# A change to a kernel

A Trainium2 kernel in raw Bass. Each change is traced through the code before it is run; then its result is given, and at the end why.

## The inputs

From the reference program:

~~~python
D_MODEL = 1024
BATCH = 1
SEQ = 2048
DEPTH = 1
D_MIX = D_MODEL
D_LRU = D_MIX // 2
D_HY = D_MIX - D_LRU
LRU_HEADS = 8
LRU_HEAD_DIM = D_LRU // LRU_HEADS
LRU_CONV = 4
LRU_C = 8.0
HY_ORDER = 2
HY_CONV = 3
HY_BANDS = 16
HY_EMB = 2 * HY_BANDS + 1
HY_FFN = 64
HY_FAST_DECAY_PCT = 0.3
HY_SLOW_DECAY_PCT = 1.5
HY_DECAY_TARGET = 1e-2
D_IN = 2 * D_LRU + (HY_ORDER + 1) * D_HY
N_GROUPS = 4
EXPERTS_PER_GROUP = 8
N_EXPERTS = N_GROUPS * EXPERTS_PER_GROUP
TOP_K = 2
D_EXPERT = D_MODEL // 2
MOE_BLOCK = 128
EPS = 1e-6
kernel_name = "hybrid_lru_hyena_hmoe_encoder"
~~~

The reference program's inputs, by name, type and shape:

~~~text
x: float32 [1, 2048, 1024]
norm_mix_g: float32 [1, 1024]
w_in: float32 [1, 1024, 2560]
lru_conv_w: float32 [1, 4, 512]
lru_conv_b: float32 [1, 512]
lru_wr_f: float32 [1, 8, 64, 64]
lru_br_f: float32 [1, 512]
lru_wi_f: float32 [1, 8, 64, 64]
lru_bi_f: float32 [1, 512]
lru_lambda_f: float32 [1, 512]
lru_wr_b: float32 [1, 8, 64, 64]
lru_br_b: float32 [1, 512]
lru_wi_b: float32 [1, 8, 64, 64]
lru_bi_b: float32 [1, 512]
lru_lambda_b: float32 [1, 512]
hy_conv_w: float32 [1, 3, 1536]
hy_conv_b: float32 [1, 1536]
hy_filt_w1: float32 [1, 33, 64]
hy_filt_b1: float32 [1, 64]
hy_filt_freq1: float32 [1, 64]
hy_filt_w2: float32 [1, 64, 64]
hy_filt_b2: float32 [1, 64]
hy_filt_freq2: float32 [1, 64]
hy_filt_w3: float32 [1, 64, 2048]
hy_skip: float32 [1, 2, 512]
grp_norm_lru_g: float32 [1, 512]
grp_norm_hy_g: float32 [1, 512]
w_out: float32 [1, 1024, 1024]
norm_ffn_g: float32 [1, 1024]
router_group_w: float32 [1, 1024, 4]
router_group_b: float32 [1, 4]
router_expert_w: float32 [1, 1024, 32]
router_expert_b: float32 [1, 32]
exp_w1: float32 [1, 32, 1024, 512]
exp_w3: float32 [1, 32, 1024, 512]
exp_w2: float32 [1, 32, 512, 1024]
norm_final_g: float32 [1024]
~~~

## The kernel

This version passes the check below. Parts that the changes do not touch are left out, as marked.

~~~python
import math
from contextlib import ExitStack
import numpy as np
import concourse.bass as bass
from concourse import mybir
from concourse.bass import ds
P = 128
SEQ, D = 2048, 1024
CH = 512
KC = D // P
CT = CH // P
NCHUNK = SEQ // 512
EPS = 1e-6
N = 2 * SEQ
R = 64
# ... lines 16 to 23 left out
IDX_COLS = LEAD + N_BLOCKS + 2
# ... lines 25 to 29 left out
    def __init__(self, eng, sem, base=0):
        self.eng, self.sem, self.base, self.n = eng, sem, base, 0
# ... lines 32 to 35 left out
BASE = 16
# ... lines 37 to 53 left out
def load_and_norm(nc, dram, hT, ident):
# ... lines 55 to 59 left out
    with ExitStack() as ctx:
        sb = lambda name, shape, dt=F32: ctx.enter_context(nc.sbuf_tensor(name, shape, dt))
        sem = PhaseSemaphores(nc, ctx)
# ... lines 63 to 68 left out
        tp = [[ctx.enter_context(nc.psum_tensor(f"tp{s}{b}", [P, 512], F32)) for b in range(2)] for s in range(2)]
        feats, w1, w2 = sb("feats", [33, SEQ]), sb("w1", [33, P]), sb("w2", [P, P])
        vec = sb("vec", [P, 4])
        arg, rnd, z1, zz = sb("arg", [P, SEQ]), sb("rnd", [P, SEQ]), sb("zf1", [P, SEQ]), sb("zz1", [P, SEQ])
        flat = [ctx.enter_context(nc.psum_tensor(f"flat{n}", [P, 512], F32)) for n in range(4)]
        par_in, w2_zero, mlp_mm, arg_ready, mlp_sin, zz_out = (sem(n) for n in ("mlp_in", "w2_zero", "mlp_mm", "arg_ready", "mlp_sin", "zz_out"))
        N_PAR = 13
        x_in = [sem(f"x_in{g}") for g in range(GROUPS)]
        gain_in, ident_in = sem("gain_in"), sem("ident_in")
        squares, steps, rstd_ready = sem("squares"), sem("n_steps"), sem("rstd_ready")
# ... lines 79 to 83 left out
        def _(sp):
            load = lambda dst, src: sp.dma_start(dst, src).then_inc(par_in, 16)
# ... lines 86 to 98 left out
            sp.dma_start(dram["ZZ"], zz[:, :]).then_inc(zz_out, 16)
# ... lines 100 to 104 left out
        def _(act):
# ... lines 106 to 115 left out
            act.activation(zz[0:R, :], arg[0:R, :], ACT.Sin).then_inc(mlp_sin, 1)
            act.activation(zz[R:P, 1:SEQ][:, ::-1], arg[R:P, 1:SEQ], ACT.Sin).then_inc(mlp_sin, 1)
            act.wait_ge(ms_ready, BASE + 1)
            act.activation(rstd[:, :], rstd[:, :], ACT.Sqrt).then_inc(rstd_ready, 1)
            with act.Fori(0, NT // 2) as it:
                for s in range(2):
                    i = it * 2 + s
                    act.wait_ge(tp_ready, BASE + i + 1)
                    for b in range(2):
                        last = act.activation(hT[:, 4 * b:4 * b + 4, ds(i * P, P)],
                                              tp[s][b].rearrange("p (k t) -> p k t", k=4), ACT.Copy)
                    last.then_inc(evacuated, 1)
        @block.vector
        def _(dve):
            step = Steps(dve, steps)
            def reduce_range(b, f):
                for n in range(4):
                    last = dve.tensor_scalar(arg[:, n * 512:(n + 1) * 512], flat[n][:, :], vec[:, b:b + 1], vec[:, f:f + 1], ALU.add, ALU.mult)
                step(last)
                step(dve.tensor_scalar(rnd[:, :], arg[:, :], 1.0 / (2 * math.pi), MAGIC, ALU.mult, ALU.add))
                step(dve.tensor_scalar(rnd[:, :], rnd[:, :], MAGIC, None, ALU.subtract))
                for part in (C1, C2, C3):
                    step(dve.scalar_tensor_tensor(out=arg[:, :], in0=rnd[:, :], scalar=-part, in1=arg[:, :], op0=ALU.mult, op1=ALU.add))
                dve.tensor_scalar(arg[:, :], arg[:, :], 3.1415925, -3.1415925, ALU.min, ALU.max).then_inc(arg_ready, 1)
            dve.memset(zz[R:P, 0:1], 0.0)
            dve.wait_ge(par_in, BASE + 16 * N_PAR)
# ... lines 142 to 147 left out
            step(dve.tensor_scalar(ssq[:, :], ssq[:, :], 1.0 / D, EPS, ALU.mult, ALU.add))
# ... lines 149 to 152 left out
            with dve.Fori(0, NT // 2) as it:
                for s in range(2):
                    i = it * 2 + s
                    dve.wait_ge(evacuated, BASE + i + 1)
                    dve.scalar_tensor_tensor(out=xn[:, s, :], in0=X[:, ds(i, 1), :].rearrange("p a d -> p (a d)"),
                                             scalar=rstd[:, ds(i, 1)], in1=gain[:, :],
                                             op0=ALU.mult, op1=ALU.mult).then_inc(xn_ready, 1)
        @block.tensor
        def _(pe):
            pe.wait_ge(par_in, BASE + 16 * N_PAR)
            for n in range(4):
                last = pe.matmul(flat[n][:, :], w1[:, :], feats[:, n * 512:(n + 1) * 512], start=True, stop=True)
            last.then_inc(mlp_mm, 1)
            pe.wait_ge(mlp_sin, BASE + 1)
            for n in range(4):
                last = pe.matmul(flat[n][:, :], w2[:, :], z1[:, n * 512:(n + 1) * 512], start=True, stop=True)
            last.then_inc(mlp_mm, 1)
            pe.wait_ge(ident_in, BASE + 16)
            with pe.Fori(0, NT // 2) as it:
                for s in range(2):
# ... lines 173 to 175 left out
                    for k in range(KC):
                        last = pe.transpose(tp[s][k // 4][:, (k % 4) * P:(k % 4 + 1) * P],
                                            xn[:, s, k * P:(k + 1) * P], ident[:, :])
                    last.then_inc(tp_ready, 1)
Q_CONV_W, Q_CONV_B, Q_BR, Q_BI, Q_LAM = 0, 4, (5, 7), (6, 8), (9, 10)
Q_HW, Q_HB, Q_GA, N_Q = 11, 20, 23, 25
def project_and_lru(nc, dram, hT, ident):
    with ExitStack() as ctx:
        sb = lambda name, shape, dt=F32: ctx.enter_context(nc.sbuf_tensor(name, shape, dt))
        sem = PhaseSemaphores(nc, ctx)
        W = sb("W", [P, 4, KC, P])
        xraw = sb("xraw", [P, 2 + SEQ + 1])
        xc = sb("xc", [P, SEQ])
# ... lines 189 to 192 left out
        I = [sb("If", [P, SEQ]), sb("Ib", [P, SEQ])]
        Q = [sb("Qf", [P, SEQ]), sb("Qb", [P, SEQ])]
        G = I[0]
        WG = sb("WG", [P, 4, P])
        prow = sb("prow", [P, P])
        zero = sb("zero", [P, 256])
        PT = sb("PT", [P, N_Q, CT])
        par = sb("par", [P, N_Q])
        sp8 = sb("sp8", [P, 6, 8])
        pj = [ctx.enter_context(nc.psum_tensor(f"pj{n}", [P, 512], F32)) for n in range(4)]
        tp = [ctx.enter_context(nc.psum_tensor(f"tr{n}", [P, 512], F32)) for n in range(4)]
        w_in = [sem(f"w_in{k}") for k in range(5)]
        par_in, zeroed, pt_t, pt_ready, lam_exp = sem("par_in"), sem("zeroed"), sem("pt_t"), sem("pt_ready"), sem("lam_exp")
        wg_in, mm_done, evac, par_ready = sem("wg_in"), sem("mm_done"), sem("evac"), sem("par_ready")
# ... lines 207 to 210 left out
        steps, if_free, lam_ready = sem("p_steps"), sem("p_act"), sem("lam_ready")
        w_v = dram["w_in"].rearrange("o (k p) n -> p (o k) n", p=P)
        USES = 9
# ... lines 214 to 216 left out
        L_out = [dram["L"][w] for w in range(3)]
        FILLED = SEQ * 2 + LEAD * P
        FILL = (N_SLOTS - FILLED) // CT
        block = sem.begin()
        @block.sync
        def _(sp):
            rows = [("lru_conv_w", Q_CONV_W), ("lru_conv_b", Q_CONV_B), ("lru_br_f", 5), ("lru_bi_f", 6),
                    ("lru_br_b", 7), ("lru_bi_b", 8), ("lru_lambda_f", 9), ("lru_lambda_b", 10),
                    ("hy_conv_w", Q_HW), ("hy_conv_b", Q_HB), ("grp_norm_lru_g", Q_GA), ("grp_norm_hy_g", Q_GA + 1)]
            sp.wait_ge(zeroed, BASE + 1)
            for name, q in rows:
                a = dram[name]
                v = a.rearrange("o j (r p) -> (o j r) p", p=P) if len(a.shape) == 3 else a.rearrange("o (r p) -> (o r) p", p=P)
                sp.dma_start(prow[q * CT:q * CT + v.shape[0], :], v).then_inc(par_in, 16)
            def load_w(k, c):
                _, col, slot, _ = tiles[k]
                sp.dma_start(W[:, slot, :, :], w_v[:, :, ds(c * P + col, P)]).then_inc(w_in[k], 16)
            def load_gates(c):
                for g, name in enumerate(gates):
                    for h in range(2):
                        src = dram[name].rearrange("o h i j -> (o h) i j")[ds(c * 2 + h, 1), :, :]
                        sp.dma_start(WG[R * h:R * h + R, g, R * h:R * h + R], src.rearrange("a i j -> (a i) j")).then_inc(wg_in, 16)
            def mm_of(c, use):
                sp.wait_ge(mm_done, BASE + c * (4 * USES) + 4 * (use + 1))
                sp.sem_inc(sp_passed, 1)
            def store_tiles(c, which):
                sp.wait_ge(tr_evac, BASE + c * 12 + 4 * (which + 1) + 4)
                sp.sem_inc(sp_passed, 1)
                sp.dma_start(L_out[which][:, :, ds(c * P, P)], tst[:, :, :]).then_inc(tst_out, 16)
# ... lines 246 to 248 left out
            def fill(c):
                rows = dram["YB"][ds(c * FILL + FILLED, FILL), :]
                sp.dma_start(rows.rearrange("(p b) (a n) -> p (b a) n", p=P, n=256),
                             zero[:, :].unsqueeze(1).broadcast_to([P, FILL // P * 4, 256])).then_inc(filled, 16)
            def iteration(c, more):
                mm_of(c, U_X)
                load_w(3, c)
                fill(c)
# ... lines 257 to 260 left out
                    load_gates(c + 1)
                    mm_of(c, U_X1)
                    load_w(2, c + 1)
                store_tiles(c, 0)
                if more:
                    mm_of(c, U_X2)
                    load_w(0, c + 1)
                store_tiles(c, 1)
                if more:
                    mm_of(c, U_G)
                    load_w(4, c + 1)
                store_tiles(c, 2)
                sp.wait_ge(y_ready, BASE + c + 1)
                sp.dma_start(dram["YT"][:, :, ds(c, 1), :].rearrange("t p c n -> p t (c n)"),
                             T[1].rearrange("p (t n) -> p t n", n=P)).then_inc(y_out, 16)
            with sp.Fori(0, CT - 1) as c:
                iteration(c, True)
            iteration(CT - 1, False)
            sp.wait_ge(tst_out, BASE + 16 * 3 * CT)
            sp.wait_ge(y_out, BASE + 16 * CT)
            sp.wait_ge(filled, BASE + 16 * CT)
# ... lines 282 to 289 stand in the diff
            pe.transpose(tp[0][:, 0:P], prow[:, :], ident[:, :]).then_inc(pt_t, 1)
            pe.wait_ge(pt_ready, BASE + 1)
            def fill(c, use, lhs, rhs, n_k, need=None):
                for n in range(NCHUNK):
                    pe.wait_ge(evac, BASE + c * (4 * USES) + 4 * use + n + 1)
# ... lines 295 to 300 stand in the diff
                fill(c, use, lambda j: W[:, slot, j, :], lambda j, n: hT[:, j, n * 512:(n + 1) * 512], KC)
            def transposes(c, which, slot):
                pe.wait_ge(hc_ready, BASE + c * 3 + which + 1)
                v = hc[:, slot, :].rearrange("p (q l) -> p l q", l=NT)
                for b in range(4):
                    pe.wait_ge(tr_evac, BASE + c * 12 + 4 * which + b + 1)
# ... lines 307 to 319 stand in the diff
                transposes(c, 1, 1)
                project(c, 4)
                transposes(c, 2, 0)
        @block.scalar
        def _(act):
            act.wait_ge(pt_ready, BASE + 1)
            act.activation(sp8[:, 0, :], sp8[:, 0, :], ACT.Exp, scale=-1.0).then_inc(lam_exp, 1)
            act.sem_inc(evac, 4)
            act.sem_inc(tr_evac, 4)
            act.wait_ge(lam_ready, BASE + 1)
            def evacuate(c, use, out, func=ACT.Copy, bias=None):
                for n in range(NCHUNK):
                    act.wait_ge(mm_done, BASE + c * (4 * USES) + 4 * use + n + 1)
                    if bias is None:
                        ins = act.activation(out(n), pj[n][:, :], func)
                    else:
                        ins = act.activation(out(n), pj[n][:, :], func, bias=bias)
                    ins.then_inc(evac, 1)
            def evacuate_transposes(c, which):
                act.wait_ge(tst_out, BASE + c * 48 + 16 * which)
                for b in range(4):
                    act.wait_ge(tr_done, BASE + c * 12 + 4 * which + b + 1)
                    act.activation(tst[:, 4 * b:4 * b + 4, :], tp[b].rearrange("p (t n) -> p t n", n=P), ACT.Copy).then_inc(tr_evac, 1)
            with act.Fori(0, CT) as c:
# ... lines 344 to 353 left out
                for d in range(2):
                    act.wait_ge(evac, BASE + c * (4 * USES) + 4 * (U_R[d] + 1) + 4)
# ... lines 356 to 369 left out
        def _(dve):
            step = Steps(dve, steps)
# ... lines 372 to 374 left out
            step(dve.tensor_copy(PT[:, :, :].rearrange("p q c -> p (q c)"), tp[0][:, 0:N_Q * CT]))
# ... lines 376 to 378 left out
            dve.tensor_tensor(sp8[:, 0, :], sp8[:, 1, :], sp8[:, 2, :], ALU.add).then_inc(pt_ready, 1)
            dve.wait_ge(lam_exp, BASE + 1)
            step(dve.tensor_scalar(sp8[:, 2, :], sp8[:, 0, :], 2.0, None, ALU.add))
# ... lines 382 to 385 left out
            for odd in range(15, 0, -2):
                step(dve.tensor_tensor(sp8[:, 4, :], sp8[:, 4, :], sp8[:, 3, :], ALU.mult))
                step(dve.tensor_scalar(sp8[:, 4, :], sp8[:, 4, :], 1.0 / odd, None, ALU.add))
            step(dve.tensor_tensor(sp8[:, 4, :], sp8[:, 4, :], sp8[:, 2, :], ALU.mult))
            step(dve.scalar_tensor_tensor(out=sp8[:, 4, :], in0=sp8[:, 4, :], scalar=2.0, in1=sp8[:, 1, :], op0=ALU.mult, op1=ALU.add))
# ... lines 391 to 393 left out
            def conv(step, out, raw, taps, q_w, stride, q_b, done):
                step(dve.tensor_scalar(out, raw[:, 0:SEQ], par[:, q_w:q_w + 1], par[:, q_b:q_b + 1], ALU.mult, ALU.add))
                for j in range(1, taps):
                    q = q_w + j * stride
                    ins = dve.scalar_tensor_tensor(out=out, in0=raw[:, j:j + SEQ], scalar=par[:, q:q + 1], in1=out,
                                                   op0=ALU.mult, op1=ALU.add)
# ... lines 400 to 402 left out
            with dve.Fori(0, CT) as c:
                step = Steps(dve, steps, c * PER_C + 27)
                dve.wait_ge(hc_ready, BASE + c * 3)
                dve.tensor_copy(par[:, :], PT[:, :, ds(c, 1)].rearrange("p q c -> p (q c)")).then_inc(par_ready, 1)
                dve.wait_ge(par_ready, BASE + c + 1)
                def hyena_conv(which, slot, use):
                    dve.wait_ge(evac, BASE + c * (4 * USES) + 4 * (use + 1) + 4)
                    dve.wait_ge(tr_done, BASE + c * 12 + (4 if which == 2 else 0))
                    conv(step, hc[:, slot, :], hraw[:, slot, :], 3, Q_HW + which, 3, Q_HB + which, hc_ready)
                def lru(d):
                    step(dve.reciprocal(Q[d][:, :], Q[d][:, :]))
                    step(dve.tensor_tensor(I[d][:, :], I[d][:, :], xc[:, :], ALU.mult))
# ... lines 415 to 417 left out
                    step(dve.tensor_scalar(Q[d][:, :], Q[d][:, :], 2.0, -1.0, ALU.mult, ALU.add))
                    o = slice(None, None, -1) if d else slice(None)
                    step(dve.tensor_tensor_scan(T[d][:, o], Q[d][:, o], I[d][:, o], 0.0, ALU.mult, ALU.add))
                dve.wait_ge(evac, BASE + c * (4 * USES) + 8)
                conv(step, xc[:, :], xraw, 4, Q_CONV_W, 1, Q_CONV_B, xc_ready)
                hyena_conv(0, 0, U_V)
                for d in range(2):
                    dve.wait_ge(tanh_ready, BASE + c * 2 + d + 1)
                    dve.tensor_scalar(Q[d][:, :], T[d][:, :], 1.0, None, ALU.add).then_inc(q1_ready, 1)
                dve.wait_ge(xc_ready, BASE + c + 1)
                dve.wait_ge(q1_ready, BASE + c * 2 + 2)
                lru(0)
                dve.sem_inc(if_free, 1)
                hyena_conv(1, 1, U_X1)
                lru(1)
                step(dve.tensor_tensor(T[0][:, :], T[0][:, :], T[1][:, :], ALU.add))
                hyena_conv(2, 0, U_X2)
                dve.wait_ge(evac, BASE + c * (4 * USES) + 4 * (U_G + 1) + 4)
                dve.tensor_tensor(T[1].rearrange("p (l q) -> p q l", q=P), T[0].rearrange("p (q l) -> p q l", l=NT),
                                  G.rearrange("p (q l) -> p q l", l=NT), ALU.mult).then_inc(y_ready, 1)
                n_steps = step.n
            assert n_steps == PER_C, n_steps
def filters(nc, dram, invn, cur):
    L = R // 2
    with ExitStack() as ctx:
        sb = lambda name, shape, dt=F32: ctx.enter_context(nc.sbuf_tensor(name, shape, dt))
        sem = PhaseSemaphores(nc, ctx)
        w3 = sb("w3", [P, 2, 512])
# ... lines 446 to 453 stand in the diff
        ka = sb("ka", [P, 2, 2, 512])
        kst = sb("kst", [P, 2, 2, 2, 512])
# ... lines 456 to 466 stand in the diff
            load = lambda dst, src: sp.dma_start(dst, src).then_inc(par_in, 16)
            load(zz[:, :], dram["ZZ"])
            for h in range(2):
                load(w3[R * h:R * h + R, :, :], dram["hy_filt_w3"].rearrange("o i (d r c) -> (o i) d r c", d=2, r=2)[:, h])
            load(fa[:, :], dram["fa_filter"])
            with sp.Fori(0, L // 4) as it:
                for s in range(4):
                    sp.wait_ge(k_ready, BASE + it * 8 + 2 * s - 6)
                    sp.dma_start(dec[:, s, :], dram["decay"][:, ds(it * 4 + s, 1), :].rearrange("p a c -> p (a c)")).then_inc(dec_in[s], 16)
                sp.dma_start(cur[:, ds(it * 2, 2), :], dram["L"][0][:, ds(it * 2, 2), :]).then_inc(cur_in, 16)
            sp.wait_ge(cur_in, BASE + 16 * (L // 4))
# ... lines 478 to 564 stand in the diff
            dve.reciprocal(invn[:, :, :], acc[:, :, :]).then_inc(inv_ready, 1)
def conv_forward(nc, dram, o, cur, skip, stage):
    with ExitStack() as ctx:
        sb = lambda name, shape, dt=F32: ctx.enter_context(nc.sbuf_tensor(f"{name}_{o}", shape, dt))
        sem = PhaseSemaphores(nc, ctx, f"_a{o}")
        fa = sb("faz", [P, 2, P])
        pa = [[ctx.enter_context(nc.psum_tensor(f"za_{o}_{s}{h}", [P, 512], F32)) for h in range(2)] for s in range(4)]
        fa_in, skip_in, mm, evac, stored = sem("fa_in"), sem("skip_in"), sem("mm"), sem("evac"), sem("stored")
        block = sem.begin()
        @block.sync
        def _(sp):
            sp.dma_start(fa[:, :, :], dram["fa_signal"]).then_inc(fa_in, 16)
            sp.dma_start(skip[:, :], dram["hy_skip"].rearrange("a o c -> (a o) c")[o].partition_broadcast(P)).then_inc(skip_in, 16)
        @block.tensor
        def _(pe):
            pe.wait_ge(fa_in, BASE + 16)
            with pe.Fori(0, NT // 4) as it:
                for s in range(4):
                    for h in range(2):
                        pe.wait_ge(evac, BASE + it * 8 + 2 * s + h - 7)
                        pe.matmul(pa[s][h][:, :], fa[:, h, :], cur[:, ds(it * 4 + s, 1), :].rearrange("p a c -> p (a c)"),
                                  start=True, stop=True).then_inc(mm, 1)
        @block.scalar
        def _(act):
            with act.Fori(0, NT // 4) as it:
                for s in range(4):
                    for h in range(2):
                        act.wait_ge(mm, BASE + it * 8 + 2 * s + h + 1)
                        act.activation(stage[:, h, ds(it * 4 + s, 1), :].rearrange("p a c -> p (a c)"), pa[s][h][:, :], ACT.Copy).then_inc(evac, 1)
                act.wait_ge(evac, BASE + it * 8 + 8)
                four = lambda a: a[:, :, ds(it * 4, 4), :].rearrange("p h l c -> p h (l c)")
# ... lines 596 to 598 left out
        def _(pool):
            pool.wait_ge(skip_in, BASE + 16)
            with pool.Fori(0, NT) as t:
                pool.wait_ge(mm, BASE + t * 2 + 2)
                tile = cur[:, ds(t, 1), :].rearrange("p a c -> p (a c)")
                pool.tensor_tensor(tile, tile, skip[:, :], ALU.mult)
def conv_blocks(nc, dram, o, gate):
    with ExitStack() as ctx:
        sb = lambda name, shape, dt=F32: ctx.enter_context(nc.sbuf_tensor(f"{name}_{o}", shape, dt))
        sem = PhaseSemaphores(nc, ctx, f"_b{o}")
# ... lines 609 to 621 left out
        def _(sp):
            with sp.Fori(0, HALF // 4) as it:
                for s in range(4):
                    j = it * 4 + s
                    sp.wait_ge(inv, BASE + it * 4 + s - 3)
                    sp.dma_start(mats[:, s, :, :], dram["mats"][ds(j, 1)].rearrange("a p m n -> (a p) m n")).then_inc(landed[s], 16)
                    for dst, src in ((zin, SA), (kin, KA)):
                        sp.dma_start(dst[:, s, :], src[ds(j, 1)].rearrange("a n c -> (a n) c")).then_inc(landed[s], 16)
                sp.dma_start(gate[:, ds(it * 2, 2), :], dram["L"][1 + o][:, ds(it * 2, 2), :]).then_inc(gate_in, 16)
            sp.wait_ge(gate_in, BASE + 16 * (HALF // 4))
        @block.tensor
        def _(pe):
            with pe.Fori(0, HALF // 4) as it:
# ... lines 635 to 651 left out
        def _(act):
            with act.Fori(0, HALF // 4) as it:
                def signal(s):
                    act.wait_ge(fwd, BASE + it * 12 + 3 * s + 1)
                    act.wait_ge(uv_ready, BASE + it * 8 + 2 * s - 2)
                    act.activation(zs[:, s % 2, :], pz[s % 2][:, :], ACT.Copy).then_inc(zs_ready, 1)
                def result(s):
                    act.wait_ge(stored[s], BASE + it * 16)
                    act.wait_ge(inv, BASE + it * 4 + s + 1)
                    act.activation(qo[:, s, :], pq[s % 2][:, :], ACT.Copy).then_inc(q_evac, 1)
                    act.wait_ge(q_evac, BASE + it * 4 + s + 1)
                    act.dma_start(SI[ds(it * 4 + s, 1)].rearrange("a n c -> (a n) c"), qo[:, s, :]).then_inc(stored[s], 16)
# ... lines 664 to 671 left out
        def _(dve):
            with dve.Fori(0, HALF // 4) as it:
# ... lines 674 to 679 left out
def conv_inverse(nc, dram, o, cur, stage, gate, invn, rB, ident):
    with ExitStack() as ctx:
        sb = lambda name, shape, dt=F32: ctx.enter_context(nc.sbuf_tensor(f"{name}_{o}", shape, dt))
        sem = PhaseSemaphores(nc, ctx, f"_c{o}")
# ... lines 684 to 690 left out
        tp = [ctx.enter_context(nc.psum_tensor(f"pt_{o}_{s}", [P, 512], F32)) for s in range(2)]
# ... lines 692 to 694 left out
        tile = lambda t, a=cur: a[:, ds(t, 1), :].rearrange("p a c -> p (a c)")
# ... lines 696 to 703 left out
        def _(pe):
# ... lines 705 to 710 left out
            def transposes(t, s):
                pe.wait_ge(gated, BASE + t + 1)
                pe.wait_ge(zt_ready, BASE + t - 1)
                for q in range(4):
                    last = pe.transpose(tp[s % 2][:, q * P:(q + 1) * P], zn[:, s, q * P:(q + 1) * P], ident[:, :])
                last.then_inc(tr, 1)
# ... lines 717 to 723 left out
        def _(pool):
            with pool.Fori(0, NT // 4) as it:
                for s in range(4):
                    pool.wait_ge(scaled, BASE + it * 4 + s + 1)
                    pool.tensor_tensor(y[:, s, :], y[:, s, :], tile(it * 4 + s), ALU.add).then_inc(added, 1)
        @block.vector
        def _(dve):
# ... lines 731 to 742 left out
            with dve.Fori(0, NT // 4 - 1) as it:
# ... lines 744 to 750 left out
            if o == 1:
                dve.wait_ge(squared, BASE + NT)
                dve.tensor_scalar(ssq[:, :], ssq[:, :], 1.0 / CH, EPS, ALU.mult, ALU.add).then_inc(ms, 1)
                dve.wait_ge(ms, BASE + 1)
                dve.reciprocal(rB[:, :], ssq[:, :]).then_inc(ms, 1)
        if o == 1:
            @block.scalar
            def _(act):
                with act.Fori(0, NT // 4) as it:
                    for q in range(4):
# ... lines 761 to 763 left out
                        act.activation(junk[:, :], zn[:, q, :], ACT.Square, accum_out=ssq[:, ds(t, 1)]).then_inc(squared, 1)
                        act.wait_ge(tr, BASE + t + 1)
                        act.wait_ge(stored[s], BASE + (t - s) * 8)
                        act.activation(zt[:, s, :], tp[s][:, :], ACT.Copy).then_inc(zt_ready, 1)
                        act.wait_ge(zt_ready, BASE + t + 1)
                        act.dma_start(dram["YT"][ds(t, 1), :, 4:8, :].rearrange("a p c n -> (a p) (c n)"), zt[:, s, :]).then_inc(stored[s], 16)
# ... lines 770 to 829 left out
def output_projection(nc, dram, LG, gAB, rB, ident):
    NL = N_GROUPS + N_EXP
    with ExitStack() as ctx:
        sb = lambda name, shape, dt=F32: ctx.enter_context(nc.sbuf_tensor(name, shape, dt))
        sem = PhaseSemaphores(nc, ctx)
# ... lines 835 to 874 left out
        def _(sp):
# ... lines 876 to 892 left out
            with sp.Fori(1, NT // 4) as it:
                for s in range(4):
                    sp.wait_ge(x2_ready, BASE + it * 8 + 2 * s - 6)
                    sp.dma_start(yt[:, s, :, :], dram["YT"][ds(it * 4 + s, 1)].rearrange("a p k n -> (a p) k n")).then_inc(y_in[s], 16)
                    sp.wait_ge(x2_ready, BASE + it * 8 + 2 * s - 2)
                    sp.dma_start(xt[:, s % 2, :], x_t[ds(it * 4 + s, 1)].rearrange("a p d -> (a p) d")).then_inc(x_in[s % 2], 16)
        @block.gpsimd
        def _(pool):
            pool.memset(rw[:, :, :], 0.0).then_inc(rw_zero, 1)
            pool.memset(ones[:, :], 1.0).then_inc(rw_zero, 1)
            with pool.Fori(0, NT // 2) as it:
                for s in range(2):
                    t = it * 2 + s
                    pool.wait_ge(sq_ready, BASE + t + 1)
                    pool.tensor_tensor(sq[:, s, 0:256], sq[:, s, 0:256], sq[:, s, 256:512], ALU.add).then_inc(sum1, 1)
                    pool.wait_ge(sum1, BASE + t + 1)
                    pool.tensor_tensor(sq[:, s, 0:128], sq[:, s, 0:128], sq[:, s, 128:256], ALU.add).then_inc(sum2, 1)
        @block.tensor
        def _(pe):
            pe.wait_ge(rw_zero, BASE + 2)
            def half(t, q, banks, k0, done, free):
                pe.wait_ge(free, BASE + t * 2)
                pe.wait_ge(y_split, BASE + t + 1)
                for c in range(2):
                    for k in range(k0, k0 + 4):
                        for i, (y, w) in enumerate(((y_hi, wo_hi), (y_hi, wo_lo), (y_lo, wo_hi))):
                            last = pe.matmul(banks[c][:, :], y[:, q % 2, k, :], w[:, k, c * 512:(c + 1) * 512],
                                             start=(k == k0 and i == 0), stop=(k == k0 + 3 and i == 2))
                    last.then_inc(done, 1)
            def transposes(t, s):
                pe.wait_ge(h_ready, BASE + t + 1)
                pe.wait_ge(hT_ready, BASE + t * 2)
                for k in range(KC):
                    last = pe.transpose(pt[k // 4][:, (k % 4) * P:(k % 4 + 1) * P], h[:, s, k * P:(k + 1) * P], ident[:, :])
                    if k % 4 == 3:
                        last.then_inc(tr, 1)
            def logits(t):
                pe.wait_ge(hT_ready, BASE + t * 2 + 2)
                pe.wait_ge(lg_ready, BASE + t)
                for k in range(KC):
                    last = pe.matmul(pl[:, 0:P], hT[:, k, :], rw[:, k, :], start=(k == 0), stop=(k == KC - 1))
                last.then_inc(lg_mm, 1)
            def step(t, q, behind=2, ahead=True):
                s = q % 2
                pe.wait_ge(sum2, BASE + t + 1)
                pe.wait_ge(rA_ms, BASE + t)
                pe.matmul(psq[:, 0:P], sq[:, s, 0:P], ones[:, :], start=True, stop=True).then_inc(ssq_mm, 1)
                if not behind:
                    pe.wait_ge(w_ready, BASE + KC // 2)
                half(t, q, pA, 0, projA, xa_ready)
                if not behind:
                    pe.wait_ge(w_ready, BASE + KC)
                if behind > 1:
                    logits(t - 2)
                half(t, q, pB, 4, projB, x2_ready)
                if behind:
                    transposes(t - 1, 1 - s)
# ... lines 950 to 954 left out
        def _(act):
            def squares(t, q):
# ... lines 957 to 961 left out
                act.activation(y_hi[:, s, :, :], yt[:, q, :, :], ACT.Copy).then_inc(y_rounded, 1)
            def turned(t, s):
                for b in range(2):
                    act.wait_ge(tr, BASE + t * 2 + b + 1)
                    act.wait_ge(lg_mm, BASE + t)
                    act.activation(hT[:, 4 * b:4 * b + 4, :], pt[b].rearrange("p (k n) -> p k n", k=4), ACT.Copy).then_inc(hT_ready, 1)
                act.dma_start(dram["H2"][ds(t * P, P), :], h[:, s, :]).then_inc(h_out[s], 16)
            def step(t, q, behind=2, ahead=True):
                s = q % 2
                act.wait_ge(rA_ms, BASE + t + 1)
                act.activation(st[:, s, 2:3], st[:, s, 1:2], ACT.Sqrt).then_inc(rA_ready, 1)
                if ahead:
                    squares(t + 1, (q + 1) % 4)
                if behind:
                    turned(t - 1, 1 - s)
                act.wait_ge(x2_ready, BASE + t * 2 + 2)
                act.dma_start(dram["X2"][ds(t, 1)].rearrange("a p d -> (a p) d"), X2[:, q, :]).then_inc(x2_out[q], 16)
                act.wait_ge(s2_ready, BASE + t)
                act.activation(junk[:, :], X2[:, q, :], ACT.Square, accum_out=st[:, s, 4:5]).then_inc(s2_ready, 1)
                act.wait_ge(ms2, BASE + t + 1)
                act.activation(st[:, s, 6:7], st[:, s, 5:6], ACT.Sqrt).then_inc(rs2, 1)
# ... lines 983 to 990 left out
        def _(dve):
            def root(t, s, col, src, width, first, done):
                dve.tensor_scalar(st[:, s, col:col + 1], src, 1.0 / width, EPS, ALU.mult, ALU.add).then_inc(first, 1)
                dve.wait_ge(first, BASE + t + 1)
                dve.reciprocal(st[:, s, col + 1:col + 2], st[:, s, col:col + 1]).then_inc(done, 1)
            def add_bias(t):
                dve.wait_ge(lg_mm, BASE + t + 1)
                dve.tensor_tensor(LG[:, ds(t, 1), :].rearrange("p a n -> p (a n)"), pl[:, 0:NL], rb[:, :], ALU.add).then_inc(lg_ready, 1)
# ... lines 999 to 1003 left out
            def step(t, q, behind=2, ahead=True):
                s = q % 2
                dve.wait_ge(ssq_mm, BASE + t + 1)
                dve.wait_ge(rA_ready, BASE + t - 1)
                root(t, s, 0, psq[:, 0:1], CH, rA_first, rA_ms)
                dve.wait_ge(rA_ready, BASE + t + 1)
                dve.wait_ge(x_in[s], BASE + (t - s) * 8 + 16)
                for c in range(2):
                    dve.wait_ge(projA, BASE + t * 2 + c + 1)
                    dve.scalar_tensor_tensor(out=xt[:, s, c * 512:(c + 1) * 512], in0=pA[c][:, :], scalar=st[:, s, 2:3],
                                             in1=xt[:, s, c * 512:(c + 1) * 512], op0=ALU.mult, op1=ALU.add).then_inc(xa_ready, 1)
                if ahead:
                    split(t + 1, (q + 1) % 4)
                if behind > 1:
                    add_bias(t - 2)
                for c in range(2):
                    dve.wait_ge(projB, BASE + t * 2 + c + 1)
                    dve.wait_ge(xa_ready, BASE + t * 2 + 2)
                    dve.wait_ge(x2_out[q], BASE + (t - q) * 4)
                    dve.scalar_tensor_tensor(out=X2[:, q, c * 512:(c + 1) * 512], in0=pB[c][:, :], scalar=rB[:, ds(t, 1)],
                                             in1=xt[:, s, c * 512:(c + 1) * 512], op0=ALU.mult, op1=ALU.add).then_inc(x2_ready, 1)
                dve.wait_ge(s2_ready, BASE + t + 1)
                root(t, s, 4, st[:, s, 4:5], D, ms2_first, ms2)
                dve.wait_ge(rs2, BASE + t + 1)
                dve.wait_ge(h_out[s], BASE + (t - s) * 8)
                dve.wait_ge(tr, BASE + t * 2 - 2)
                dve.scalar_tensor_tensor(out=h[:, s, :], in0=X2[:, q, :], scalar=st[:, s, 6:7],
                                         in1=gain[:, :], op0=ALU.mult, op1=ALU.mult).then_inc(h_ready, 1)
# ... lines 1032 to 1044 left out
def route(nc, dram, LG, gates, slots, idx, nblk, ident):
    NL = N_GROUPS + N_EXP
    FAR = 99.0
    with ExitStack() as ctx:
        sb = lambda name, shape, dt=F32: ctx.enter_context(nc.sbuf_tensor(name, shape, dt))
        sem = PhaseSemaphores(nc, ctx)
# ... lines 1051 to 1054 left out
        zero = sb("zero6", [P, IDX_COLS], I32)
# ... lines 1056 to 1069 left out
        pp, pt = ctx.enter_context(nc.psum_tensor("pp", [P, 512], F32)), ctx.enter_context(nc.psum_tensor("ptot", [P, 512], F32))
        pr = ctx.enter_context(nc.psum_tensor("prows", [P, 512], F32))
        c_in, steps, e_ready, exp_done, M_ready, counted = (sem(n) for n in ("c_in", "r_steps", "e_ready", "exp_done", "M_ready", "counted"))
        filled, slots_ready, zeroed, rows_in, rows_ready, rows_t = (sem(n) for n in ("filled", "slots_ready", "zeroed6", "rows_in", "rows_ready", "rows_t"))
# ... lines 1074 to 1076 left out
        def _(sp):
            for dst, name in ((tri, "tri"), (ones, "ones"), (pos8, "pos8"), (thr, "thr"), (tok, "tok")):
                sp.dma_start(dst[:, :], dram[name]).then_inc(c_in, 16)
            sp.wait_ge(zeroed, BASE + 1)
            sp.dma_start(dram["slot_tok"].rearrange("(p b) o -> p (b o)", p=P), zero[:, :]).then_inc(filled, 16)
# ... lines 1082 to 1084 left out
        def _(pool):
            pool.memset(zero[:, :], 0).then_inc(zeroed, 1)
# ... lines 1087 to 1110 left out
        def _(dve):
# ... lines 1112 to 1134 left out
            dve.tensor_tensor(Ms[:, :, :], flat[0], flat[1], ALU.add).then_inc(M_ready, 1)
# ... lines 1136 to 1165 left out
def experts(nc, dram, nblk, idx, ident):
    with ExitStack() as ctx:
        sb = lambda name, shape, dt=F32: ctx.enter_context(nc.sbuf_tensor(name, shape, dt))
        sem = PhaseSemaphores(nc, ctx)
# ... lines 1170 to 1183 left out
        px, py = [bank("px0"), bank("px1")], [bank("pyy0"), bank("pyy1")]
# ... lines 1185 to 1217 left out
        def _(pool):
            def gather(B):
                pool.tensor_copy(cur[:, :], idx[:, ds(B + LEAD, 1)]).then_inc(idx_ready, 1)
# ... lines 1221 to 1236 left out
        def _(pe):
# ... lines 1238 to 1244 left out
            def transpose_x(B):
                pe.wait_ge(xg_in, B * 16 + 16)
                for h in range(2):
                    pe.wait_ge(xlo_ready, BASE + B * 2 + h - 1)
                    for k in range(4 * h, 4 * h + 4):
                        last = pe.transpose(px[h][:, (k % 4) * P:(k % 4 + 1) * P], xg[:, k * P:(k + 1) * P], ident[:, :])
                    last.then_inc(trx, 1)
            def transpose_a():
                for k in range(FT):
                    last = pe.transpose(pta[:, k * P:(k + 1) * P], a[:, k * P:(k + 1) * P], ident[:, :])
                last.then_inc(tra, 1)
# ... lines 1256 to 1288 left out
        def _(act):
            def split_x(B):
                for h in range(2):
                    act.wait_ge(trx, BASE + B * 2 + h + 1)
                    act.activation(x_hi[:, 4 * h:4 * h + 4, :], px[h].rearrange("p (k n) -> p k n", k=4), ACT.Copy).then_inc(xhi_ready, 1)
            def split_a(B):
                act.wait_ge(tra, BASE + B + 1)
                act.activation(a_hi[:, :, :], pta.rearrange("p (k n) -> p k n", k=FT), ACT.Copy).then_inc(ahi_ready, 1)
            def store_y(B):
# ... lines 1298 to 1303 left out
                act.dma_start(dram["YB"][ds(B * P, P), :], yb[:, :]).then_inc(y_out, 16)
# ... lines 1305 to 1359 left out
        sb = lambda name, shape, dt=F32: ctx.enter_context(nc.sbuf_tensor(name, shape, dt))
        sem = PhaseSemaphores(nc, ctx)
# ... lines 1362 to 1431 left out
            def step(t, q, ahead=True):
                if ahead:
                    add_expert(t + 1, (q + 1) % 4, 0)
                root(t, q)
                if ahead:
                    add_expert(t + 1, (q + 1) % 4, 1)
                scale(t, q)
# ... lines 1439 to 1457 left out
        sb = lambda stack, name, shape, dt=F32: stack.enter_context(nc.sbuf_tensor(name, shape, dt))
# ... lines 1459 to 1505 left out
~~~

## The check

Each version is built for the chip and then run in the instruction-level simulator with its race detector on. The run must end, and the outputs must be finite and agree with the reference within bounds. A version can fail by a data race, a semaphore race, a deadlock, NaN or inf, wrong values, a read of memory that it has not written, or a refusal by the build. The simulator fills memory that was never written with NaN and refuses most reads of bytes that still belong to an earlier tile.

## Change 1, to the kernel above

~~~diff
--- before.py
+++ after.py
@@ -282,8 +282,7 @@
         @block.gpsimd
         def _(pool):
             pool.memset(prow[:, :], 0.0)
-            pool.memset(zero[:, :], 0.0)
-            pool.memset(WG[:, :, :], 0.0).then_inc(zeroed, 1)
+            pool.memset(zero[:, :], 0.0).then_inc(zeroed, 1)
         @block.tensor
         def _(pe):
             pe.wait_ge(par_in, BASE + 16 * 12)
@@ -295,6 +294,15 @@
                     for k in range(n_k):
                         last = pe.matmul(pj[n][:, :], lhs(k), rhs(k, n), start=(k == 0), stop=(k == n_k - 1))
                     last.then_inc(mm_done, 1)
+            def gate_heads(c, g):
+                def head(h, n):
+                    rows = slice(R * h, R * h + R)
+                    return pe.matmul(pj[n][rows, :], WG[rows, g, rows], xc[rows, n * 512:(n + 1) * 512], start=True, stop=True)
+                for n in range(NCHUNK):
+                    pe.wait_ge(evac, BASE + c * (4 * USES) + 4 * (2 + g) + n + 1)
+                    head(n % 2, n)
+                for n in range(NCHUNK):
+                    head(1 - n % 2, n).then_inc(mm_done, 1)
             def project(c, k):
                 _, _, slot, use = tiles[k]
                 pe.wait_ge(w_in[k], BASE + c * 16 + 16)
@@ -307,13 +315,13 @@
                     for q in range(4):
                         last = pe.transpose(tp[b][:, q * P:(q + 1) * P], v[:, 4 * b + q], ident[:, :])
                     last.then_inc(tr_done, 1)
-            with pe.Fori(0, CT) as c:
+            for c in range(CT):
                 project(c, 0)
                 project(c, 1)
                 pe.wait_ge(xc_ready, BASE + c + 1)
                 pe.wait_ge(wg_in, BASE + c * (16 * 8) + 16 * 8)
                 for g in range(4):
-                    fill(c, 2 + g, lambda j, g=g: WG[:, g, :], lambda j, n: xc[:, n * 512:(n + 1) * 512], 1)
+                    gate_heads(c, g)
                 project(c, 2)
                 transposes(c, 0, 0)
                 project(c, 3)
@@ -446,8 +454,6 @@
         fa = sb("fa", [P, P])
         ones = sb("ones", [P, P])
         zz = sb("zz", [P, SEQ])
-        zb = sb("zb", [P, 4, P])
-        mask = sb("mask", [P, 2, R])
         dec = sb("dec", [P, 4, 512])
         kt = sb("kt", [P, 4, 2, 512])
         acc = sb("acc", [P, 2, 512])
@@ -456,11 +462,12 @@
         pk = [[ctx.enter_context(nc.psum_tensor(f"pk{s}{o}", [P, 512], F32)) for o in range(2)] for s in range(2)]
         pa = [[ctx.enter_context(nc.psum_tensor(f"pa{s}{o}", [P, 512], F32)) for o in range(2)] for s in range(2)]
         par_in = sem("f_in")
-        steps, dec_in, zb_ready, kgen, k_ready = sem("f_steps"), [sem(f"dec_in{s}") for s in range(4)], sem("zb_ready"), sem("kgen"), sem("k_ready")
+        steps, dec_in, kgen, k_ready = sem("f_steps"), [sem(f"dec_in{s}") for s in range(4)], sem("kgen"), sem("k_ready")
         fa_done, kst_ready, kst_out, norm_mm, inv_ready = sem("fa_done"), sem("kst_ready"), [sem(f"kst_out{i}") for i in range(2)], sem("norm_mm"), sem("inv_ready")
-        summed, mask_ready, abs_ready = sem("summed"), sem("mask_ready"), sem("abs_ready")
+        summed, abs_ready = sem("summed"), sem("abs_ready")
         cur_in = sem("cur_in")
         N_PAR = 4
+        zview = zz.rearrange("p (q l) -> p l q", l=L)
         block = sem.begin()
         @block.sync
         def _(sp):
@@ -478,87 +485,79 @@
         @block.gpsimd
         def _(pool):
             pool.memset(ones[:, :], 1.0)
-            pool.wait_ge(par_in, BASE + 16 * N_PAR)
-            pool.wait_ge(mask_ready, BASE + 1)
             pool.memset(acc[:, :, :], 0.0).then_inc(summed, 1)
-            view = zz.rearrange("p (q l) -> p l q", l=L)
-            def spread(j, s):
-                pool.wait_ge(kgen, BASE + j * 2 - 6)
-                pool.tensor_tensor(zb[:, s % 4, :].rearrange("p (h q) -> p h q", h=2),
-                                   view[:, ds(j, 1), :].broadcast_to([P, 2, R]), mask[:, :, :], ALU.mult).then_inc(zb_ready, 1)
-            def add_up(j, s):
-                for o in range(2):
-                    pool.wait_ge(abs_ready, BASE + j * 2 + o + 1)
-                    pool.wait_ge(summed, BASE + j * 2 + 1)
-                    pool.tensor_tensor(acc[:, o, :], acc[:, o, :], ka[:, s % 2, o, :], ALU.add).then_inc(summed, 1)
-            spread(0, 0)
-            spread(1, 1)
-            with pool.Fori(0, L // 4 - 1) as it:
+            with pool.Fori(0, L // 4) as it:
                 for s in range(4):
-                    spread(it * 4 + s + 2, s + 2)
-                    add_up(it * 4 + s, s)
-            for s in range(4):
-                if s < 2:
-                    spread(L - 4 + s + 2, s + 2)
-                add_up(L - 4 + s, s)
+                    for o in range(2):
+                        pool.wait_ge(abs_ready, BASE + it * 8 + 2 * s + o + 1)
+                        pool.wait_ge(summed, BASE + it * 8 + 2 * s + o)
+                        pool.tensor_tensor(acc[:, o, :], acc[:, o, :], ka[:, s % 2, o, :], ALU.add).then_inc(summed, 1)
         @block.tensor
         def _(pe):
             pe.wait_ge(par_in, BASE + 16 * N_PAR)
             def generate(j, s):
-                pe.wait_ge(zb_ready, BASE + j + 1)
+                def direction(h, o):
+                    rows = slice(R * h, R * h + R)
+                    return pe.matmul(pk[s % 2][o][rows, :], zview[rows, j, :], w3[rows, o, :], start=True, stop=True)
                 pe.wait_ge(k_ready, BASE + j * 2 - 2)
-                for o in range(2):
-                    pe.matmul(pk[s % 2][o][:, :], zb[:, s % 4, :], w3[:, o, :], start=True, stop=True).then_inc(kgen, 1)
+                direction(0, 0)
+                direction(1, 1)
+                direction(1, 0).then_inc(kgen, 1)
+                direction(0, 1).then_inc(kgen, 1)
             def transform(j, s):
                 for o in range(2):
                     pe.wait_ge(k_ready, BASE + j * 2 + o + 1)
                     pe.wait_ge(kst_ready, BASE + j * 2 + o - 3)
                     pe.matmul(pa[s % 2][o][:, :], fa[:, :], kt[:, s, o, :], start=True, stop=True).then_inc(fa_done, 1)
             generate(0, 0)
-            with pe.Fori(0, L // 4 - 1) as it:
-                for s in range(4):
-                    generate(it * 4 + s + 1, s + 1)
-                    transform(it * 4 + s, s)
-            for s in range(4):
-                if s < 3:
-                    generate(L - 4 + s + 1, s + 1)
-                transform(L - 4 + s, s)
+            for j in range(L):
+                if j + 1 < L:
+                    generate(j + 1, (j + 1) % 4)
+                transform(j, j % 4)
             pe.wait_ge(summed, BASE + 1 + 8 * (L // 4))
             for o in range(2):
                 last = pe.matmul(pk[0][o][:, :], ones[:, :], acc[:, o, :], start=True, stop=True)
             last.then_inc(norm_mm, 1)
         @block.scalar
         def _(act):
-            with act.Fori(0, L // 4) as it:
-                for pair in range(2):
+            def magnitude(j, s):
+                for o in range(2):
+                    act.wait_ge(k_ready, BASE + j * 2 + o + 1)
+                    act.wait_ge(summed, BASE + j * 2 + o - 2)
+                    act.activation(ka[:, s % 2, o, :], kt[:, s % 4, o, :], ACT.Abs).then_inc(abs_ready, 1)
+            def keep(it, s):
+                pair = s // 2
+                if s % 2 == 0:
                     act.wait_ge(kst_out[pair], BASE + it * (16 * 2))
-                    for s in (2 * pair, 2 * pair + 1):
-                        for o in range(2):
-                            act.wait_ge(fa_done, BASE + it * 8 + 2 * s + o + 1)
-                            act.activation(kst[:, pair, o, s % 2, :], pa[s % 2][o][:, :], ACT.Copy).then_inc(kst_ready, 1)
+                for o in range(2):
+                    act.wait_ge(fa_done, BASE + it * 8 + 2 * s + o + 1)
+                    act.activation(kst[:, pair, o, s % 2, :], pa[s % 2][o][:, :], ACT.Copy).then_inc(kst_ready, 1)
+                if s % 2 == 1:
                     act.wait_ge(kst_ready, BASE + it * 8 + 4 * pair + 4)
                     for o in range(2):
                         act.dma_start(dram["KA"][o][:, ds(it * 4 + 2 * pair, 2), :], kst[:, pair, o, :, :]).then_inc(kst_out[pair], 16)
+            magnitude(0, 0)
+            with act.Fori(0, L // 4 - 1) as it:
+                for s in range(4):
+                    magnitude(it * 4 + s + 1, s + 1)
+                    keep(it, s)
+            for s in range(4):
+                if s < 3:
+                    magnitude(L - 4 + s + 1, s + 1)
+                keep(L // 4 - 1, s)
             for pair in range(2):
                 act.wait_ge(kst_out[pair], BASE + 16 * 2 * (L // 4))
         @block.vector
         def _(dve):
             step = Steps(dve, steps)
-            step(dve.memset(mask[:, :, :], 0.0))
-            for h in range(2):
-                last = dve.memset(mask[R * h:R * h + R, h, :], 1.0)
-            last.then_inc(mask_ready, 1)
             with dve.Fori(0, L // 4) as it:
                 for s in range(4):
                     dve.wait_ge(dec_in[s], BASE + it * 16 + 16)
                     for o in range(2):
                         dve.wait_ge(kgen, BASE + it * 8 + 2 * s + o + 1)
                         dve.wait_ge(fa_done, BASE + it * 8 + 2 * s + o - 7)
+                        dve.wait_ge(abs_ready, BASE + it * 8 + 2 * s + o - 7)
                         dve.tensor_tensor(kt[:, s, o, :], pk[s % 2][o][:, :], dec[:, s, :], ALU.mult).then_inc(k_ready, 1)
-                        dve.wait_ge(k_ready, BASE + it * 8 + 2 * s + o + 1)
-                        dve.wait_ge(summed, BASE + it * 8 + 2 * s + o - 2)
-                        dve.scalar_tensor_tensor(out=ka[:, s % 2, o, :], in0=kt[:, s, o, :], scalar=-1.0, in1=kt[:, s, o, :],
-                                                 op0=ALU.mult, op1=ALU.max).then_inc(abs_ready, 1)
             dve.wait_ge(norm_mm, BASE + 1)
             for o in range(2):
                 step(dve.tensor_scalar(acc[:, o, :], pk[0][o][:, :], EPS, None, ALU.add))
~~~

### Trace

1. Hunks in order.
 - LRU pool: the `WG` memset goes; `zeroed` moves to the `zero` memset.
 - PE: new `gate_heads` writes half-banks of `pj[n]` from 64×64 blocks of `WG` and halves of `xc`, using `evac` and `mm_done`.
 - PE channel loop: `Fori` becomes Python `range(CT)`; gates call `gate_heads`.
 - `filters` allocations: `zb`, `mask`, `zb_ready`, `mask_ready` go; `zview` is added.
 - Pool: spreading goes; the add loop is one `Fori` with waits on `abs_ready` and `summed`.
 - PE: `generate` makes four half-height matmuls into `pk`; the loop over 32 j is unrolled.
 - ACT: `magnitude` writes `ka` with Abs; `keep` does the old copies and stores.
 - DVE: mask setup and the abs instruction go; a wait on `abs_ready` is added before `kt` is written.

2. Does anything read `WG` bytes that are no longer zeroed? `load_gates` writes `WG[R * h:R * h + R, g, R * h:R * h + R]` for four g and two h, eight DMAs. The read is `WG[rows, g, rows]` with the same rows: exactly the loaded diagonal blocks. `pe.wait_ge(wg_in, BASE + c * (16 * 8) + 16 * 8)` covers all eight. The off-diagonal bytes have no reader.

3. Does `zeroed` still cover `prow`? The increment sits on the last Pool memset. Each Q7 core takes its partitions of both memsets in order, and completion joins all cores, so the SP loads into `prow` and the stores from `zero` follow both.

4. `gate_heads` banks. The issue order (h, n) is (0,0), (1,1), (0,2), (1,3), (1,0), (0,1), (1,2), (0,3). Operands start at partitions 0 or 64, and outputs at the matching 0 or 64. Bank 0 is written by entries 1 and 5, bank 1 by 2 and 6. The Trainium skill's TensorE page says matmuls start and complete in program order, with row tiles able to overlap. Neighbouring entries use different banks, and the two halves of a bank are different quadrants. Entry 5 follows entry 4 in the same row tile. No conflicting bank pair is found.

5. Gate counts. For c=0, g=0 the waits are evac 9, 10, 11, 12; the initial four and uses 0 and 1 supply 12. Each second half increments `mm_done` once, in bank order, after the first half of that bank. Four per use holds the stride of 36. For c=3, g=3 the waits are 108+20+1 to 108+20+4, met by the previous use. All previous-use matmuls are already issued, so ACT can meet them. Integer c suits the printed waits.

6. Values in `generate`. The old `zb[p, h, q]` was `zz[p, q*32+j]` on half h and zero elsewhere. The new product contracts only half h into output rows 64h to 64h+63. `zview` has shape [128, 32, 64], so the stationary operand is [64, 64] with step 32, and `w3[rows, o, :]` is [64, 512]. Same sums. `par_in` at four covers `zz`, both `w3` halves and `fa`.

7. `generate` banks and counts. The order is (0,0), (1,1), (1,0), (0,1). The first `kgen` increment follows both halves of bank o=0, the second both halves of o=1. DVE's `kgen` wait of 2j+o+1 therefore matches. Reuse of `pk[s % 2]` waits `k_ready` 2j−2, the completion of j−2: 0 at j=1, 28 at j=15, 60 at j=31. The two row tiles overlap only on different banks.

8. `kt` and `ka` reuse. DVE writes slot s for j after `fa_done` and `abs_ready` at 2j+o−7, which is (j−4, o). ACT reads `kt` after `k_ready` 2j+o+1. `ka[s % 2, o]` is free once `summed` reaches 1+2(j−2)+o+1 = 2j+o−2, the printed wait. With Abs on ACT, the removed DVE self-wait has no remaining reader behind it.

9. Could ACT and PE block each other? ACT runs magnitude(0), magnitude(1), keep(0). magnitude(1) needs generate(1), which PE issues before transform(0). At j=15, transform(15) needs `kst_ready` for j=13, kept before magnitude(15). At the end s=3 skips magnitude, and keep(7, 3) waits `fa_done` 64. The chain advances.

10. Pool accumulation. The memset of `acc` increments `summed` to 1. The add (j, o) reads the result of (j−1, o), whose completion count is 2j+o. At j=1, o=0 the wait is 2; at j=15, o=1 it is 31; at j=31, o=1 it is 63. All match. The final PE wait is 65 = 1 + 64.

11. What does the first add wait for? At j=0, o=0, `pool.wait_ge(summed, BASE + it * 8 + 2 * s + o)` is BASE+0, already true at phase start. The memset's own increment makes BASE+1. The removed line waited `BASE + j * 2 + 1`, thus 1. The new add both reads and writes `acc[:, 0, :]`, which the memset wrote.

12. Does another wait carry that order? `abs_ready` 1 comes from magnitude(0, 0), which waits `k_ready` 1 and `summed` BASE−2. `k_ready` comes through `kgen`, `par_in` and `dec_in`; none includes the memset. Only Pool program order remains. For o=1 the wait is 1, which the memset (or a later increment) must supply.

13. Is program order enough? The Trainium skill's GPSIMD page says completion gates what waits on the semaphore and does not hold back the next Pool instruction; its named stale read concerns partitions of a different core, while here each core keeps its own. So silicon may well read the right values, and real time between memset and add is long. The kernel itself, however, orders same-engine dependencies explicitly: Pool waits `sum1` between two adds on `sq`, and ACT waits `s2_ready` before rewriting `junk`. A detector that works from semaphore order would have no edge here.

14. Remaining: `ones` precedes the `acc` memset and is covered by `summed` 65. Final use of `pk[0]` follows all `k_ready` through the adds.

15. Weighing: values, banks and deadlock all close. The one open place is the first Pool add against the `acc` memset, unordered by any semaphore on every schedule. The forecast is a data race on `acc`, with the reservation that a detector crediting Pool's in-order work on the same partitions would let it pass.

Verdict before the run: it fails with a data race (chance of passing: 36 in 100).

### Result

The version failed with a data race.

~~~text
RaceCondition: Single-core race (core 0)
READ(acc) without proper synchronization with prior op WRITE(acc) which is Pool instruction #9, but this READ is only synchronized with Pool instructions through #7.
Prior Instruction I-2418 :  PL Memset out=[dt.float32@acc_set:[[1024, 128], [1, 1024]]] mode=Const constant=0  update:S[summed]++1
Current Instruction I-2432 :  PL TensorTensor wait:S[summed]>=R[Pool_tmp_2429] out=[dt.float32@acc_set:[[1024, 128], [1, 512]]] in=[dt.float32@acc_set:[[1024, 128], [1, 512]], dt.float32@ka_set:[[2048, 128], [1, 512]]] op=AluOpType.add  update:S[summed]++1
~~~

## Trying a fix

Steps 11 to 13 found it: Pool memset #9, I-2418, raises `summed` to BASE+1, but I-2432, the first add, waits for BASE+0. Its read of `acc` is therefore synchronized only through Pool #7. The wait must count the memset; restoring BASE+2j+1 does so.

~~~diff
--- before.py
+++ after.py
@@ -491,5 +491,5 @@
                     for o in range(2):
                         pool.wait_ge(abs_ready, BASE + it * 8 + 2 * s + o + 1)
-                        pool.wait_ge(summed, BASE + it * 8 + 2 * s + o)
+                        pool.wait_ge(summed, BASE + it * 8 + 2 * s + 1)
                         pool.tensor_tensor(acc[:, o, :], acc[:, o, :], ka[:, s % 2, o, :], ALU.add).then_inc(summed, 1)
         @block.tensor
~~~

At j=0 both adds now wait for the memset's increment. For later j, BASE+2j+1 counts the memset and all 2j earlier adds, including the last writer of either half of `acc`. Every counted increment precedes the wait in Pool order, so no deadlock follows, and the total stays 65. The remaining risk is a hidden fault in the half-height matmuls or the magnitude chain; their printed counts and banks close. Chance of passing: 85 in 100.

The patched version passed the check.

The pass confirms that counting the memset closes the race; the patched version was not run on a chip. It cures the fault with a real completion edge. For o=0 and j≥1 it also waits for (j−1, 1), one count more than `acc[:, 0, :]` needs. For o=1 the count takes in the memset and the adds of earlier j only. It does not take in (j, 0), the last writer of the other half, as the try's words "either half" suggest; the add (j, 1) does not touch that half. A wait for `summed` at BASE+1 before the `Fori` would keep the change's formula; no run tried that.

## Why change 1 failed

The deciding rule comes from the message: this check's race detector does not take Pool program order as ordering a read after a write. Before the change, `pool.wait_ge(summed, BASE + j * 2 + 1)` supplied the edge. The GPSIMD page agrees that consecutive Pool instructions are no barrier between Q7 cores, though its stale read crosses cores. Here both operands start at partition 0, so each core rereads its own partitions; harm on a chip is unclear.

The trace in hindsight. The forecast of a data race on `acc` was right. Steps 11 and 12 decided it and hold: the first wait asks for nothing, and `abs_ready` gives no other route to the memset. Step 11's "already true at phase start" rested on the left-out `PhaseSemaphores`, and the message bears it out. Step 13 left open how the detector treats Pool's program order; the message settles that it gives no credit for it here. The patched version's pass agrees with the trace's closures on gates, banks and deadlock under the simulator.

To carry over. When a semaphore wait in an accumulation loop is rewritten with a new index formula, evaluate it on the first trip against the initialising write's own increment, even when that write sits on the same Pool queue.
